# A change to a kernel

A Trainium2 kernel in raw Bass. Each change is traced through the code before it is run; then its result is given, and at the end why.

## The inputs

From the reference program:

~~~python
D_MODEL = 1024
BATCH = 1
SEQ = 2048
DEPTH = 1
CHUNK = 128
A_GROUPS = 8
A_GROUP_DIM = D_MODEL // A_GROUPS
A_WIDTH = A_GROUPS * A_GROUP_DIM
B_HEADS = 8
B_HEAD_DIM = D_MODEL // B_HEADS
B_WIDTH = B_HEADS * B_HEAD_DIM
Q_BLOCK = 128
EPS = 1e-6
IN_WIDTHS = (A_WIDTH, A_WIDTH, A_WIDTH, B_WIDTH, B_WIDTH, B_WIDTH, B_WIDTH, D_MODEL, D_MODEL)
IN_PROJ_WIDTH = sum(IN_WIDTHS)
SPLIT_POINTS = tuple(int(p) for p in np.cumsum(IN_WIDTHS)[:-1])
kernel_name = "hybrid_gmlp_stickbreaking_gated_block"
_drawn_inputs = setup_inputs
def setup_inputs(seed: int = 0) -> dict:
    key = jax.random.key(seed)
    ks = jax.random.split(key, 11)
    f32 = jnp.float32
    x = jax.random.normal(ks[0], (BATCH, SEQ, D_MODEL), f32)
    norm_in = 1.0 + 0.02 * jax.random.normal(ks[1], (DEPTH, D_MODEL), f32)
    w_in = jax.random.normal(ks[2], (DEPTH, D_MODEL, IN_PROJ_WIDTH), f32) * D_MODEL ** -0.5
    norm_v = 1.0 + 0.02 * jax.random.normal(ks[3], (DEPTH, A_WIDTH), f32)
    w_s = jax.random.normal(ks[4], (DEPTH, A_GROUPS, CHUNK, CHUNK), f32) * (0.5 * CHUNK ** -0.5)
    b_s = 1.0 + 0.02 * jax.random.normal(ks[5], (DEPTH, A_GROUPS, CHUNK), f32)
    w_o_gmlp = jax.random.normal(ks[6], (DEPTH, A_WIDTH, D_MODEL), f32) * A_WIDTH ** -0.5
    w_o_sb = jax.random.normal(ks[7], (DEPTH, B_WIDTH, D_MODEL), f32) * B_WIDTH ** -0.5
    w_out = jax.random.normal(ks[8], (DEPTH, D_MODEL, D_MODEL), f32) * D_MODEL ** -0.5
    norm_final = 1.0 + 0.02 * jax.random.normal(ks[9], (D_MODEL,), f32)
    return {"x": x, "norm_in": norm_in, "w_in": w_in, "norm_v": norm_v, "w_s": w_s,
            "b_s": b_s, "w_o_gmlp": w_o_gmlp, "w_o_sb": w_o_sb, "w_out": w_out,
            "norm_final": norm_final}
def setup_inputs(seed=0):
    import zlib
    import numpy as np
    out = dict(_drawn_inputs(seed))
    spreads = {}
    factors = {'norm_in': 5.694, 'norm_v': 8.0, 'b_s': 8.0, 'norm_final': 2.849}
    for name, (base, spread) in spreads.items():
        noise = np.random.default_rng([zlib.crc32(name.encode()), seed]).standard_normal(out[name].shape)
        drawn = base * np.exp(spread * noise) if base else spread * noise
        out[name] = __import__('jax').numpy.asarray(drawn.astype(out[name].dtype))
    for name, factor in factors.items():
        out[name] = (out[name] * factor).astype(out[name].dtype)
    return out
~~~

## The kernel

This version passes the check below. Parts that the changes do not touch are left out, as marked.

~~~python
from contextlib import ExitStack
import concourse.bass as bass
from concourse import mybir
from concourse.alu_op_type import AluOpType as ALU
ACT = mybir.ActivationFunctionType
F32 = mybir.dt.float32
F32R = mybir.dt.float32r
P = 128
D = 1024
S = 2048
KT = D // P
NT = S // P
CW = 512
NC = S // CW
HEADS = 8
GROUPS = 8
# ... lines 17 to 19 left out
WT = 2 * P
BANKS = 8
class Scope:
    def __init__(self, nc, memory, prefix):
        self.nc, self.memory, self.prefix, self.used = nc, memory, prefix, []
    def clear(self):
        self.nc.clear_and_free_semaphores(self.used)
        self.nc.all_engine_barrier()
    def sb(self, name, shape, dt=F32):
        return self.memory.enter_context(self.nc.sbuf_tensor(f"{self.prefix}_{name}", shape, dt))
    def ps(self, name, shape):
        return self.memory.enter_context(self.nc.psum_tensor(f"{self.prefix}_{name}", shape, F32))
    def sem(self, name):
        self.used.append(self.nc.alloc_semaphore(name=f"{self.prefix}_{name}"))
        return self.used[-1]
    def sems(self, name, n):
        return [self.sem(f"{name}{i}") for i in range(n)]
def wait_past(eng, sem, count):
    if not (isinstance(count, int) and count == 0):
        eng.wait_ge(sem, count)
# ... lines 40 to 43 left out
class Projection:
    def __init__(self, sc, act_hi, act_lo, banks):
        self.act_hi, self.act_lo, self.banks = act_hi, act_lo, banks
        self.stage = sc.sb("w_stage", [P, 2, KT, WT])
        self.w_hi = sc.sb("w_hi", [P, 2, KT, WT], F32R)
        self.w_lo = sc.sb("w_lo", [P, 2, KT, WT], F32R)
        self.w_loaded = sc.sems("w_loaded", 2)
        self.hi_split = sc.sems("hi_split", 2)
        self.w_ready = sc.sems("w_ready", 2)
        self.full = [sc.sems(f"full{b}_", BANKS) for b in range(2)]
        self.free = sc.sems("free", BANKS)
# ... lines 55 to 71 left out
    def multiply(self, pe, turn, b):
        pe.wait_ge(self.w_ready[b], turn + 1)
        for m in range(2):
            for c in range(NC):
                i = m * NC + c
                out, cols, ws = self.banks[i][:, :], slice(c * CW, (c + 1) * CW), slice(m * P, (m + 1) * P)
                pe.wait_ge(self.free[i], 2 * turn + b + 1)
                for k in range(KT):
                    hi, lo = self.w_hi[:, b, k, ws], self.w_lo[:, b, k, ws]
                    pe.matmul(out, hi, self.act_hi[:, k, cols], start=(k == 0), stop=False)
                    pe.matmul(out, hi, self.act_lo[:, k, cols], start=False, stop=False)
                    mm = pe.matmul(out, lo, self.act_hi[:, k, cols], start=False, stop=(k == KT - 1))
                mm.then_inc(self.full[b][i], 1)
def make_identity(pool, ident, zeroed, done):
    pool.memset(ident[:, :], 0.0).then_inc(zeroed, 1)
# ... lines 87 to 93 stand in the diff
    single = [(VA, ACT.Gelu_apprx_tanh, s["va_T"]), (Q, ACT.Copy, s["q_T"]), (K, ACT.Copy, s["k_T"]),
              (VB, ACT.Copy, s["vb_T"]), (ZB, ACT.Silu, s["zb_T"]), (GA, ACT.Sigmoid, s["ga_T"]),
              (GB, ACT.Sigmoid, s["gb_T"])]
    UZ = KT // 2
    PER = D // WT // 2
    TURNS = UZ + PER * len(single)
    with ExitStack() as memory:
        sc = Scope(nc, memory, "in")
        h_hi = sc.sb("h_hi", [P, KT, S], F32R)
        h_lo = sc.sb("h_lo", [P, KT, S], F32R)
# ... lines 104 to 110 stand in the diff
        mean_sq = sc.sb("mean_sq", [P, 2])
        inv_rms = sc.sb("inv_rms", [P, 2])
        minus_half = sc.sb("minus_half", [P, 1])
        gain_loaded, zeroed, ident_done, half_set = (
            sc.sem(n) for n in ("gain_loaded", "zeroed", "ident_done", "half_set"))
        x_loaded = sc.sems("x_loaded", 2)
        squared = sc.sems("squared", 2)
        mean_done = sc.sems("mean_done", 2)
        rms_done = sc.sems("rms_done", 2)
        scaled = sc.sems("scaled", 2)
        turned = sc.sems("turned", 2)
        hi_done = sc.sems("hi_done", 2)
        lo_done = sc.sems("lo_done", 2)
# ... lines 124 to 128 left out
        def _(sp):
# ... lines 130 to 135 left out
            with sp.Fori(1, NT // 2) as t:
                for b in range(2):
                    tile = sp.snap(2 * t + b)
                    sp.wait_ge(turned[b], t)
                    sp.dma_start(x_sb[:, b], x_t[bass.ds(tile, 1)].rearrange("a p d -> p (a d)"))\
                        .then_inc(x_loaded[b], 16)
            with sp.Fori(1, UZ) as t:
                for b in range(2):
                    u_at, z_at = sp.snap(U + (2 * t + b) * P), sp.snap(ZA + (2 * t + b) * P)
                    pj.load(sp, t, b, [(pj.stage[:, b, :, 0:P], w_k[:, :, bass.ds(u_at, P)]),
                                       (pj.stage[:, b, :, P:WT], w_k[:, :, bass.ds(z_at, P)])])
            for n, (at, _, _) in enumerate(single):
                with sp.Fori(0, PER) as t:
# ... lines 149 to 154 stand in the diff
            make_identity(pool, ident, zeroed, ident_done)
            pool.wait_ge(half_set, 1)
            with pool.Fori(0, NT // 2) as t:
                for b in range(2):
                    pool.wait_ge(mean_done[b], t + 1)
                    pool.tensor_tensor(inv_rms[:, b:b + 1], mean_sq[:, b:b + 1], minus_half[:, :],
                                       ALU.pow).then_inc(rms_done[b], 1)
# ... lines 162 to 169 left out
        def _(act):
            def sum_squares(t, b):
                act.wait_ge(x_loaded[b], 16 * t + 16)
                act.activation(o_sb[:, 2 * b:2 * b + 2].rearrange("p a c -> p (a c)"), x_sb[:, b], ACT.Square,
                               accum_out=sq_sum[:, b:b + 1]).then_inc(squared[b], 1)
# ... lines 175 to 186 left out
            last = NT // 2 - 1
# ... lines 188 to 231 left out
        def _(dve):
            def mean(t, b):
                dve.wait_ge(squared[b], t + 1)
                dve.tensor_scalar(mean_sq[:, b:b + 1], sq_sum[:, b:b + 1], 1.0 / D, EPS, ALU.mult, ALU.add)\
                    .then_inc(mean_done[b], 1)
# ... lines 237 to 260 left out
            last = NT // 2 - 1
# ... lines 262 to 270 left out
        def _(pe):
            pe.wait_ge(ident_done, 1)
            with pe.Fori(0, NT // 2) as t:
                for b in range(2):
                    pe.wait_ge(scaled[b], t + 1)
                    pe.wait_ge(lo_done[b], t + 1)
                    for k in range(KT):
                        ins = pe.transpose(banks[2 * b + k // 4][:, (k % 4) * P:(k % 4 + 1) * P],
                                           x_sb[:, b, k * P:(k + 1) * P], ident[:, :])
                    ins.then_inc(turned[b], 1)
            for b in range(2):
                pe.wait_ge(lo_done[b], NT // 2 + 1)
# ... lines 283 to 305 stand in the diff
        w_sb = sc.sb("w_sb", [P, GROUPS, P])
        wT_hi = sc.sb("wT_hi", [P, GROUPS, P], F32R)
        wT_lo = sc.sb("wT_lo", [P, GROUPS, P], F32R)
        bias = sc.sb("bias", [P, GROUPS, P])
        gain = sc.sb("gain", [P, GROUPS])
        va = sc.sb("va", [P, 2, GROUPS, P])
        uz = sc.sb("uz", [P, 2, GROUPS, P])
# ... lines 313 to 315 left out
        squares = sc.sb("squares", [P, D])
        sq_sum, mean_sq, inv_rms = (sc.sb(n, [P, 2]) for n in ("sq_sum", "mean_sq", "inv_rms"))
        minus_half = sc.sb("minus_half", [P, 1])
# ... lines 319 to 325 stand in the diff
        m_ps = sc.ps("m_ps", [P, D])
        p_ps = [sc.ps(f"p_ps{n}", [P, CW]) for n in range(4)]
# ... lines 328 to 334 stand in the diff
                "turned", "squared", "mean_done", "rms_done", "v_hi_done", "v_lo_done", "mixed", "gained",
                "biased", "y_done", "y_hi_done", "y_lo_done"))
        va_loaded, uz_loaded, gate_loaded, stored = (
            sc.sems(n, 2) for n in ("va_loaded", "uz_loaded", "gate_loaded", "stored"))
        full, gated = sc.sem("full"), sc.sem("gated")
        block = memory.enter_context(nc.Block())
        def per_two_chunks(eng, body):
            body(0, False)
# ... lines 343 to 350 stand in the diff
                first = isinstance(tile, int) and tile < 2
                if not first:
                    sp.wait_ge(turned, tile - 1)
                sp.dma_start(va[:, b], va_n[:, :, bass.ds(at, P)]).then_inc(va_loaded[b], 16)
                if not first:
                    sp.wait_ge(y_done, tile - 1)
# ... lines 357 to 373 stand in the diff
                    ats = [snap((2 * t + b + 1) * PW + n * P) for n in range(PT)]
                    wait_past(sp, stored[b], 16 * t)
                    sp.dma_start(gate[:, b], ga_k[:, :, bass.ds(at, PW)]).then_inc(gate_loaded[b], 16)
                    if not (last and b == 1):
# ... lines 378 to 383 stand in the diff
            make_identity(pool, ident, zeroed, ident_done)
            pool.wait_ge(w_loaded, 16)
            pool.affine_select(out=w_sb[:, :, :], in_=w_sb[:, :, :], compare_op=ALU.is_ge, fill=0.0, base=0,
# ... lines 387 to 399 stand in the diff
                act.wait_ge(turned, tile + 1)
                act.activation(squares[:, :], v_ps[:, :], ACT.Square,
                               accum_out=sq_sum[:, b:b + 1]).then_inc(squared, 1)
            def round_v(tile, b):
                act.wait_ge(rms_done, tile + 1)
                if not isinstance(tile, int) or tile >= 2:
                    act.wait_ge(mixed, tile - 1)
                act.activation(v_hi[:, b], v_ps[:, :], ACT.Copy, scale=inv_rms[:, b:b + 1])\
                    .then_inc(v_hi_done, 1)
            def round_y(tile, b, chunk, cb):
                act.wait_ge(y_done, tile + 1)
                if not isinstance(chunk, int) or chunk >= 2:
                    act.wait_ge(full, KT * chunk - KT)
# ... lines 413 to 423 stand in the diff
                    if not (last and b == 1):
                        nxt = PT * (chunk + 1)
                        sum_squares(nxt, 0)
                        round_v(nxt, 0)
# ... lines 428 to 438 left out
        def _(dve):
            def mean(tile, b):
                dve.wait_ge(squared, tile + 1)
                dve.tensor_scalar(mean_sq[:, b:b + 1], sq_sum[:, b:b + 1], 1.0 / D, EPS, ALU.mult,
                                  ALU.add).then_inc(mean_done, 1)
            def rest_v(tile, b):
                dve.wait_ge(v_hi_done, tile + 1)
                dve.scalar_tensor_tensor(v_lo[:, b], v_ps[:, :], inv_rms[:, b:b + 1],
                                         v_hi[:, b].bitcast(F32), ALU.mult, ALU.subtract).then_inc(v_lo_done, 1)
            def gain_mix(tile, b):
                dve.wait_ge(mixed, tile + 1)
                dve.tensor_tensor(y[:, b], m_ps[:, :].rearrange("p (g t) -> p g t", g=GROUPS),
                                  gain[:, :].unsqueeze(2).to_broadcast([P, GROUPS, P]), ALU.mult)\
                    .then_inc(gained, 1)
            def times_uz(tile, b, loads):
                dve.wait_ge(biased, tile + 1)
                dve.wait_ge(uz_loaded[b], 16 * loads)
                dve.tensor_tensor(y[:, b], y[:, b], uz[:, b], ALU.mult).then_inc(y_done, 1)
            def rest_y(tile, b, cb):
                dve.wait_ge(y_hi_done, tile + 1)
                dve.tensor_tensor(ya_lo[:, cb, :, b * P:(b + 1) * P], y[:, b],
                                  ya_hi[:, cb, :, b * P:(b + 1) * P].bitcast(F32), ALU.subtract)\
                    .then_inc(y_lo_done, 1)
            dve.wait_ge(w_hi_done, 1)
            dve.tensor_tensor(wT_lo[:, :, :].rearrange("p g t -> p (g t)"), m_ps[:, :],
# ... lines 464 to 476 stand in the diff
                    def apply_gate(k):
                        if k == 0:
# ... lines 479 to 507 left out
        def _(pe):
            def turn(tile, b, loads):
                pe.wait_ge(va_loaded[b], 16 * loads)
                wait_past(pe, v_lo_done, tile)
                for g in range(GROUPS):
                    ins = pe.transpose(v_ps[:, g * P:(g + 1) * P], va[:, b, g, :], ident[:, :])
                ins.then_inc(turned, 1)
            def mix(tile, b):
                pe.wait_ge(v_lo_done, tile + 1)
                wait_past(pe, gained, tile)
                for g in range(GROUPS):
# ... lines 519 to 521 left out
                    mm = pe.matmul(m_ps[:, gs], v_lo[:, b, gs], wT_hi[:, g], start=False, stop=True)
                mm.then_inc(mixed, 1)
            pe.wait_ge(ident_done, 1)
            pe.wait_ge(masked, 1)
            for g in range(GROUPS):
                ins = pe.transpose(m_ps[:, g * P:(g + 1) * P], w_sb[:, g, :], ident[:, :])
# ... lines 528 to 535 stand in the diff
                    chunk = 2 * t + b
                    def project(k):
                        if k == 0:
                            pe.wait_ge(y_lo_done, PT * chunk + PT)
                        if isinstance(chunk, int) and chunk == 0 and k % 2 == 0:
                            pe.wait_ge(wo_lo_done, k // 2 + 1)
# ... lines 542 to 544 left out
                        for j in range(KT):
                            pe.matmul(out, wo_hi[:, j, ks], ya_hi[:, b, j], start=(j == 0), stop=False)
                            pe.matmul(out, wo_hi[:, j, ks], ya_lo[:, b, j], start=False, stop=False)
                            mm = pe.matmul(out, wo_lo[:, j, ks], ya_hi[:, b, j], start=False, stop=(j == KT - 1))
# ... lines 549 to 558 left out
QT = CW // P
NSUP = NT // QT
ZW = CW
Z_BANKS = 3
# ... lines 563 to 568 left out
SPLITS = [("q", 0), ("q", 1), ("q", 2), ("k", 0), ("k", 1), ("q", 3), ("k", 2), ("k", 3)]
# ... lines 570 to 580 left out
def b_steps(sup):
    wide, narrow = list(range(1, QT * sup + 1)), list(reversed(range(QT * sup + 1, QT * (sup + 1))))
    order = [0]
# ... lines 584 to 591 left out
def head_order(last):
# ... lines 593 to 605 left out
    order, pending = [], []
# ... lines 607 to 621 left out
    def product():
        _, sup, kt = waiting.pop(0)
# ... lines 624 to 635 left out
def places(order):
    seen = dict.fromkeys("ZWTP", 0)
    for e in order:
        kind = {"V": "T", "B": "T"}.get(e[0], e[0])
# ... lines 640 to 646 stand in the diff
    FIRST = sum(len(z_pieces(n)) for n in range(NSUP - 1))
    W_BUFS = 4
    RESTS = 4
    assert PRODUCTS % W_BUFS == 0
    with ExitStack() as memory:
        sc = Scope(nc, memory, "att")
        ident = sc.sb("ident", [P, P])
# ... lines 654 to 660 stand in the diff
        rest = [sc.sb(f"rest{n}", [P, S + 1]) for n in range(RESTS)]
        wT_hi = [sc.sb(f"wT_hi{n}", [P, CW], F32R) for n in range(W_BUFS)]
        wT_lo = [sc.sb(f"wT_lo{n}", [P, CW], F32R) for n in range(W_BUFS)]
        zb = [sc.sb(f"zb{n}", [P, CW]) for n in range(2)]
        y = [sc.sb(f"y{n}", [P, CW]) for n in range(2)]
        z_ps = [sc.ps(f"z_ps{n}", [P, ZW]) for n in range(Z_BANKS)]
        t_ps = [sc.ps(f"t_ps{n}", [P, CW]) for n in range(T_BANKS)]
# ... lines 668 to 674 stand in the diff
        scanned = sc.sem("scanned")
        weighted = sc.sem("weighted")
        turned = sc.sem("turned")
        hi_copied, lo_copied = sc.sem("hi_copied"), sc.sem("lo_copied")
        product = sc.sem("product")
        zb_loaded, y_done, stored = (sc.sems(n, 2) for n in ("zb_loaded", "y_done", "stored"))
# ... lines 681 to 696 left out
        V_READ = max(n + 1 for n, e in enumerate(kinds) if e[0] == "V")
# ... lines 698 to 716 left out
        def _(sp):
            def load_qk(h):
                row = h * P if isinstance(h, int) else sp.snap(h * P)
                if not isinstance(h, int) or h > 0:
                    sp.wait_ge(qk_done, len(SPLITS) * h)
                sp.dma_start(q_in[:, :], s["q_T"][bass.ds(row, P), :]).then_inc(qk_loaded, 16)
                sp.dma_start(k_in[:, :], s["k_T"][bass.ds(row, P), :]).then_inc(qk_loaded, 16)
            def body(h, last):
# ... lines 725 to 730 left out
                for sup in range(NSUP):
                    n = sup % 2
                    cols = slice(sup * CW, (sup + 1) * CW)
                    wait_past(sp, y_done[n], 2 * h + sup // 2)
                    sp.dma_start(zb[n][:, :], s["zb_T"][bass.ds(row, P), cols]).then_inc(zb_loaded[n], 16)
                    if sup >= 1:
                        m = (sup - 1) % 2
                        sp.wait_ge(y_done[m], 2 * h + ((sup - 1) // 2 + 1))
                        sp.dma_start(s["yb_T"][bass.ds(row, P), (sup - 1) * CW:sup * CW], y[m][:, :])\
                            .then_inc(stored[m], 16)
# ... lines 741 to 752 stand in the diff
                sp.wait_ge(stored[n], 16 * 2 * HEADS)
        @block.gpsimd
        def _(pool):
# ... lines 756 to 775 left out
        def _(act):
# ... lines 777 to 882 left out
        def _(pe):
            def logits(i, at, width, h, n):
# ... lines 885 to 892 left out
                mm = pe.matmul(out, q_lo[:, qs], k_hi[:, ks], start=False, stop=not diagonal)
                if diagonal:
                    mm = pe.matmul(z_ps[n % Z_BANKS][:, width - P:width], ident_r[:, :], mask_r[:, :],
                                   start=False, stop=True)
                mm.then_inc(z_full, 1)
            def body(h, last):
                for e, n in places(head_order(last)):
# ... lines 900 to 903 left out
                    elif e[0] == "Z":
                        sup = e[1] // QT
# ... lines 906 to 924 left out
                    elif e[0] == "P":
                        _, sup, kt = e
# ... lines 927 to 929 left out
                        if kt == 0:
                            wait_past(pe, y_done[(sup - Y_BANKS) % 2], 2 * h + (sup - Y_BANKS) // 2 + 1)
                        ks, hi, lo = slice(kt * P, (kt + 1) * P), wT_hi[n % W_BUFS], wT_lo[n % W_BUFS]
                        pe.matmul(bank[:, c0:], v_hi[:, ks], hi[:, c0:], start=(kt == 0), stop=False)
                        pe.matmul(bank[:, c0:], v_hi[:, ks], lo[:, c0:], start=False, stop=False)
                        pe.matmul(bank[:, c0:], v_lo[:, ks], hi[:, c0:], start=False,
                                  stop=(('B', sup, kt) == b_steps(sup)[-1])).then_inc(product, 1)
            pe.wait_ge(consts, 2)
            for n, e in enumerate(early):
                if e == z_pieces(e[1] // QT)[0]:
# ... lines 940 to 950 stand in the diff
        wo_hi, wo_lo, wf_hi, wf_lo = (sc.sb(n, [P, KT, D], F32R) for n in ("wo_hi", "wo_lo", "wf_hi", "wf_lo"))
        y_in = sc.sb("y_in", [P, KT, PW])
# ... lines 953 to 970 stand in the diff
        full, gated, merged, m_hi_done, m_lo_done = (
            sc.sem(n) for n in ("full", "gated", "merged", "m_hi_done", "m_lo_done"))
        x_loaded, full_out, summed, squared, mean_done, rms_done, o_done, stored = (
# ... lines 974 to 985 stand in the diff
                return v if isinstance(v, int) else sp.snap(v)
            def load_x(c, n, tile):
# ... lines 988 to 1013 stand in the diff
        def _(pool):
            pool.memset(minus_half[:, :], -0.5).then_inc(half_set, 1)
            pool.wait_ge(half_set, 1)
            with pool.Fori(0, NPW) as c:
                for n in range(PT):
                    pool.wait_ge(mean_done[n], c + 1)
                    pool.tensor_tensor(inv_rms[:, n:n + 1], mean_sq[:, n:n + 1], minus_half[:, :],
                                       ALU.pow).then_inc(rms_done[n], 1)
        @block.scalar
        def _(act):
            def round_y(c):
                act.wait_ge(y_loaded, 16 * c + 16)
                wait_past(act, full, KT * c)
                act.activation(y_hi[:, :, :], y_in[:, :, :], ACT.Copy).then_inc(y_hi_done, 1)
            def body(c, last):
                for k in range(KT):
                    act.wait_ge(merged, KT * c + (k + 1))
                    if k == 0:
# ... lines 1032 to 1037 stand in the diff
                    act.wait_ge(summed[n], c + 1)
                    wait_past(act, stored[n], 16 * c)
                    act.activation(o_sb[:, n], x_sb[:, n], ACT.Square, accum_out=sq_sum[:, n:n + 1])\
                        .then_inc(squared[n], 1)
                for n in range(PT):
                    act.wait_ge(o_done[n], c + 1)
# ... lines 1044 to 1050 stand in the diff
            body(NPW - 1, True)
            for n in range(PT):
                act.wait_ge(stored[n], 16 * NPW)
        @block.vector
        def _(dve):
            def rest_y(c):
                dve.wait_ge(y_hi_done, c + 1)
                dve.tensor_tensor(y_lo[:, :, :], y_in[:, :, :], y_hi[:, :, :].bitcast(F32), ALU.subtract)\
                    .then_inc(y_lo_done, 1)
            def body(c, last):
                def rest_m(k):
                    dve.wait_ge(m_hi_done, KT * c + (k + 1))
                    dve.tensor_tensor(m_lo[:, k], gate[:, k], m_hi[:, k].bitcast(F32), ALU.subtract)\
                        .then_inc(m_lo_done, 1)
                dve.wait_ge(gate_loaded, 16 * c + 16)
                dve.wait_ge(pa_loaded, 16 * c + 16)
                for k in range(KT):
                    dve.wait_ge(full, KT * c + (k + 1))
                    dve.tensor_tensor(gate[:, k], p_ps[k % 4][:, 0:PW], gate[:, k], ALU.mult).then_inc(gated, 1)
                    dve.wait_ge(gated, KT * c + (k + 1))
                    dve.tensor_tensor(gate[:, k], gate[:, k], pa[:, k], ALU.add).then_inc(merged, 1)
# ... lines 1072 to 1077 stand in the diff
                    dve.wait_ge(x_loaded[n], 16 * c + 16)
                    dve.wait_ge(full_out[n], c + 1)
                    dve.tensor_tensor(x_sb[:, n], acc[n][:, :], x_sb[:, n], ALU.add).then_inc(summed[n], 1)
                    dve.wait_ge(squared[n], c + 1)
                    dve.tensor_scalar(mean_sq[:, n:n + 1], sq_sum[:, n:n + 1], 1.0 / D, EPS, ALU.mult,
                                      ALU.add).then_inc(mean_done[n], 1)
                    dve.wait_ge(rms_done[n], c + 1)
# ... lines 1085 to 1091 stand in the diff
                body(c, False)
            body(NPW - 1, True)
        @block.tensor
        def _(pe):
            def body(c):
                first = isinstance(c, int)
                pe.wait_ge(y_lo_done, c + 1)
                for k in range(KT):
                    if first and k % 2 == 0:
                        pe.wait_ge(w_lo_done, k // 2 + 1)
                    if not (first and k < 4):
                        pe.wait_ge(gated, KT * c + (k - 3))
                    out_, ks = p_ps[k % 4][:, 0:PW], slice(k * P, (k + 1) * P)
                    for j in range(KT):
                        pe.matmul(out_, wo_hi[:, j, ks], y_hi[:, j], start=(j == 0), stop=False)
# ... lines 1107 to 1137 stand in the diff
    import concourse.bacc as bacc
    from concourse.bass_utils import run_bass_kernel_spmd
    nc = bacc.Bacc("TRN2", target_bir_lowering=False, num_devices=1)
    arrays, args = {}, []
    for name in _INS:
        a = np.ascontiguousarray(inputs[name])
        arrays[f"in_{name}"] = a
        args.append(nc.dram_tensor(f"in_{name}", a.shape, mybir.dt.from_np(a.dtype), kind="ExternalInput").ap())
# ... lines 1146 to 1149 left out
~~~

## The check

Each version is built for the chip and then run in the instruction-level simulator with its race detector on. The run must end, and the outputs must be finite and agree with the reference within bounds. A version can fail by a data race, a semaphore race, a deadlock, NaN or inf, wrong values, a read of memory that it has not written, or a refusal by the build. The simulator fills memory that was never written with NaN and refuses most reads of bytes that still belong to an earlier tile. The race detector takes semaphore waits and drains, with what follows from them, as order. Queue order serves between TensorE's matmuls and transposes, except in the row-tile case below; on another engine it does not order a compute instruction's write after an earlier compute instruction's read, whatever the distance. It also counts as data races, when nothing orders them, two engines on one PSUM bank and 32-partition quadrant, reads included; two matmuls from different row tiles of one tiling mode into one bank and quadrant; and two Pool instructions in which different Q7 cores both read or both write the same 16 partitions, the cores being counted from each operand's start partition. A wait on an engine's compute instruction covers its earlier compute instructions. Most reads of SBUF or PSUM bytes last written under another tensor's name are refused, padding included.

## Change 1, to the kernel above

~~~diff
--- before.py
+++ after.py
@@ -87,7 +87,7 @@
     pool.wait_ge(zeroed, 1)
     pool.affine_select(out=ident[:, :], in_=ident[:, :], compare_op=ALU.not_equal, fill=1.0, base=0,
                        pattern=[[-1, P]], channel_multiplier=1).then_inc(done, 1)
-def norm_and_project(nc, x, norm_in, w_in, s):
+def norm_and_project(nc, x, norm_in, w_in, w_o_gmlp, s, carried):
     x_t = x.rearrange("a (t p) d -> (a t) p d", p=P)
     w_k = w_in.rearrange("a (k p) f -> p (a k) f", p=P)
     U, VA, ZA, Q, K, VB, ZB, GA, GB = (i * D for i in range(9))
@@ -104,7 +104,7 @@
         banks = [sc.ps(f"bank{i}", [P, CW]) for i in range(BANKS)]
         pj = Projection(sc, h_hi, h_lo, banks)
         o_sb = sc.sb("o_sb", [P, BANKS, CW])
-        x_sb = sc.sb("x_sb", [P, 2, D])
+        x_sb = carried.as_tiles(0)
         gain = sc.sb("gain", [P, D])
         ident = sc.sb("ident", [P, P])
         sq_sum = sc.sb("sq_sum", [P, 2])
@@ -149,6 +149,9 @@
                     for b in range(2):
                         w_at = sp.snap(at + (2 * t + b) * WT)
                         pj.load(sp, t + (UZ + n * PER), b, pj.by_rows(b, w_k, w_at))
+                if n == 0:
+                    sp.wait_ge(turned[1], NT // 2)
+                    sp.dma_start(carried.as_weights(0), w_piece(w_o_gmlp, 0)).then_inc(carried.wo_a_loaded, 16)
         @block.gpsimd
         def _(pool):
             pool.memset(minus_half[:, :], -0.5).then_inc(half_set, 1)
@@ -283,23 +286,25 @@
             with pe.Fori(0, TURNS) as t:
                 for b in range(2):
                     pj.multiply(pe, t, b)
+N_CARRIED = 3
 PW = 2 * P
 PT = PW // P
 NPW = S // PW
-def split_weight_pieces(act, dve, pieces, loaded, hi_done, lo_done):
-    for n, (stage, hi, lo) in enumerate(pieces):
-        if act is not None:
-            act.wait_ge(loaded[n % 2], 16 * (n // 2 + 1))
-            act.activation(hi, stage, ACT.Copy).then_inc(hi_done, 1)
-        if dve is not None:
-            dve.wait_ge(hi_done, n + 1)
-            dve.tensor_tensor(lo, stage, hi.bitcast(F32), ALU.subtract).then_inc(lo_done, 1)
-def gate_and_project_a(nc, norm_v, w_s, b_s, w_o_gmlp, s):
+def w_piece(w, n):
+    return w.rearrange("a (k p) f -> p (a k) f", p=P)[:, :, n * WT:(n + 1) * WT]
+def round_weights(act, pieces, n, hi_done):
+    stage, hi, _, loaded, count = pieces[n]
+    act.wait_ge(loaded, count)
+    act.activation(hi, stage, ACT.Copy).then_inc(hi_done, 1)
+def rest_weights(dve, pieces, n, hi_done, lo_done):
+    stage, hi, lo, _, _ = pieces[n]
+    dve.wait_ge(hi_done, n + 1)
+    dve.tensor_tensor(lo, stage, hi.bitcast(F32), ALU.subtract).then_inc(lo_done, 1)
+def gate_and_project_a(nc, norm_v, w_s, b_s, w_o_gmlp, s, carried):
     va_n = s["va_T"].rearrange("(g c) s -> c g s", c=P)
     uz_n = s["uz_T"].rearrange("(g c) s -> c g s", c=P)
     ga_k = s["ga_T"].rearrange("(k p) s -> p k s", p=P)
     pa_k = s["pa_T"].rearrange("(k p) s -> p k s", p=P)
-    w_k = w_o_gmlp.rearrange("a (k p) f -> p (a k) f", p=P)
     with ExitStack() as memory:
         sc = Scope(nc, memory, "a")
         ident = sc.sb("ident", [P, P])
@@ -319,7 +324,6 @@
         ya_hi = sc.sb("ya_hi", [P, 2, KT, PW], F32R)
         ya_lo = sc.sb("ya_lo", [P, 2, KT, PW], F32R)
         gate = sc.sb("gate", [P, 2, KT, PW])
-        wo_stage = sc.sb("wo_stage", [P, 2, KT, WT])
         wo_hi = sc.sb("wo_hi", [P, KT, D], F32R)
         wo_lo = sc.sb("wo_lo", [P, KT, D], F32R)
         v_ps = sc.ps("v_ps", [P, D])
@@ -328,7 +332,7 @@
         w_loaded, bias_loaded, gain_loaded, zeroed, ident_done, half_set, masked, w_turned, w_hi_done, w_done = (
             sc.sem(n) for n in ("w_loaded", "bias_loaded", "gain_loaded", "zeroed", "ident_done", "half_set",
                                 "masked", "w_turned", "w_hi_done", "w_done"))
-        wo_loaded = sc.sems("wo_loaded", 2)
+        wo_loaded = sc.sem("wo_loaded")
         wo_hi_done, wo_lo_done = sc.sem("wo_hi_done"), sc.sem("wo_lo_done")
         turned, squared, mean_done, rms_done, v_hi_done, v_lo_done, mixed, gained, biased, y_done, y_hi_done, \
             y_lo_done = (sc.sem(n) for n in (
@@ -343,8 +347,9 @@
             with eng.Fori(1, NPW // 2 - 1) as t:
                 body(t, False)
             body(NPW // 2 - 1, True)
-        wo_pieces = [(wo_stage[:, n % 2], wo_hi[:, :, n * WT:(n + 1) * WT], wo_lo[:, :, n * WT:(n + 1) * WT])
-                     for n in range(D // WT)]
+        N_WO = D // WT
+        wo_pieces = [(carried.as_weights(n % 3), wo_hi[:, :, n * WT:(n + 1) * WT], wo_lo[:, :, n * WT:(n + 1) * WT],
+                      *((wo_loaded, 16 * n) if n else (carried.wo_a_loaded, 16))) for n in range(N_WO)]
         @block.sync
         def _(sp):
             def load_tile(tile, b, at):
@@ -357,17 +362,23 @@
                 sp.dma_start(uz[:, b], uz_n[:, :, bass.ds(at, P)]).then_inc(uz_loaded[b], 16)
             def snap(x):
                 return x if isinstance(x, int) else sp.snap(x)
+            def load_wo(n):
+                if n >= 2:
+                    sp.wait_ge(wo_loaded, 16 * (n - 1))
+                if n >= 3:
+                    sp.wait_ge(wo_lo_done, n - 2)
+                sp.dma_start(wo_pieces[n][0], w_piece(w_o_gmlp, n)).then_inc(wo_loaded, 16)
+            sp.dma_start(va[:, 0], va_n[:, :, 0:P]).then_inc(va_loaded[0], 16)
             sp.dma_start(w_sb[:, :, :], w_s[0].rearrange("g t s -> t g s")).then_inc(w_loaded, 16)
-            for n in range(2):
-                load_tile(n, n, n * P)
+            sp.dma_start(va[:, 1], va_n[:, :, P:2 * P]).then_inc(va_loaded[1], 16)
             with nc.allow_non_contiguous_dma(reason="1024 gains, one to a partition"):
                 sp.dma_start(gain[:, :], norm_v[0].rearrange("(g c) -> c g", c=P)).then_inc(gain_loaded, 16)
             sp.dma_start(bias[:, :, :].rearrange("p g t -> p (g t)"),
                          b_s.rearrange("a g t -> a (g t)").to_broadcast([P, D])).then_inc(bias_loaded, 16)
-            for n, (stage, _, _) in enumerate(wo_pieces):
-                if n >= 2:
-                    sp.wait_ge(wo_lo_done, n - 1)
-                sp.dma_start(stage, w_k[:, :, n * WT:(n + 1) * WT]).then_inc(wo_loaded[n % 2], 16)
+            sp.dma_start(uz[:, 0], uz_n[:, :, 0:P]).then_inc(uz_loaded[0], 16)
+            sp.dma_start(uz[:, 1], uz_n[:, :, P:2 * P]).then_inc(uz_loaded[1], 16)
+            for n in range(1, N_WO):
+                load_wo(n)
             def body(t, last):
                 for b in range(2):
                     at = snap((2 * t + b) * PW)
@@ -378,6 +389,10 @@
                         for n in range(PT):
                             load_tile(PT * (2 * t + b + 1) + n, n, ats[n])
             per_two_chunks(sp, body)
+            sp.wait_ge(wo_lo_done, N_WO)
+            for n, name in enumerate(("q_T", "k_T")):
+                sp.dma_start(carried.buffer[n][:, :], s[name][0:P, :]).then_inc(carried.q_k_loaded, 16)
+            sp.dma_start(carried.buffer[2][:, :], s["vb_T"][0:P, :]).then_inc(carried.v_loaded, 16)
         @block.gpsimd
         def _(pool):
             pool.memset(minus_half[:, :], -0.5).then_inc(half_set, 1)
@@ -387,13 +402,21 @@
                                pattern=[[0, GROUPS], [-1, P]], channel_multiplier=1).then_inc(masked, 1)
             pool.wait_ge(half_set, 1)
             pool.wait_ge(bias_loaded, 16)
-            with pool.Fori(0, NT // 2) as t:
+            def rms(tile, b):
+                pool.wait_ge(mean_done, tile + 1)
+                pool.tensor_tensor(inv_rms[:, b:b + 1], mean_sq[:, b:b + 1], minus_half[:, :],
+                                   ALU.pow).then_inc(rms_done, 1)
+            def add_bias(tile, b):
+                pool.wait_ge(gained, tile + 1)
+                pool.tensor_tensor(y[:, b], y[:, b], bias[:, :, :], ALU.add).then_inc(biased, 1)
+            rms(0, 0)
+            rms(1, 1)
+            add_bias(0, 0)
+            add_bias(1, 1)
+            with pool.Fori(1, NT // 2) as t:
                 for b in range(2):
-                    pool.wait_ge(mean_done, 2 * t + b + 1)
-                    pool.tensor_tensor(inv_rms[:, b:b + 1], mean_sq[:, b:b + 1], minus_half[:, :],
-                                       ALU.pow).then_inc(rms_done, 1)
-                    pool.wait_ge(gained, 2 * t + b + 1)
-                    pool.tensor_tensor(y[:, b], y[:, b], bias[:, :, :], ALU.add).then_inc(biased, 1)
+                    rms(2 * t + b, b)
+                    add_bias(2 * t + b, b)
         @block.scalar
         def _(act):
             def sum_squares(tile, b):
@@ -413,11 +436,15 @@
                 act.activation(ya_hi[:, cb, :, b * P:(b + 1) * P], y[:, b], ACT.Copy).then_inc(y_hi_done, 1)
             act.wait_ge(w_turned, 1)
             act.activation(wT_hi[:, :, :].rearrange("p g t -> p (g t)"), m_ps[:, :], ACT.Copy).then_inc(w_hi_done, 1)
-            for n in range(PT):
-                sum_squares(n, n)
-                round_v(n, n)
-                round_y(n, n, 0, 0)
-            split_weight_pieces(act, None, wo_pieces, wo_loaded, wo_hi_done, None)
+            sum_squares(0, 0)
+            round_v(0, 0)
+            round_weights(act, wo_pieces, 0, wo_hi_done)
+            sum_squares(1, 1)
+            round_v(1, 1)
+            round_y(0, 0, 0, 0)
+            round_y(1, 1, 0, 0)
+            for n in range(1, N_WO):
+                round_weights(act, wo_pieces, n, wo_hi_done)
             def body(t, last):
                 for b in range(2):
                     chunk = 2 * t + b
@@ -464,13 +491,19 @@
                               wT_hi[:, :, :].rearrange("p g t -> p (g t)").bitcast(F32), ALU.subtract)\
                 .then_inc(w_done, 1)
             dve.wait_ge(gain_loaded, 16)
-            for n in range(PT):
-                mean(n, n)
-                rest_v(n, n)
-                gain_mix(n, n)
-                times_uz(n, n, 1)
-                rest_y(n, n, 0)
-            split_weight_pieces(None, dve, wo_pieces, None, wo_hi_done, wo_lo_done)
+            mean(0, 0)
+            rest_v(0, 0)
+            rest_weights(dve, wo_pieces, 0, wo_hi_done, wo_lo_done)
+            mean(1, 1)
+            rest_v(1, 1)
+            gain_mix(0, 0)
+            times_uz(0, 0, 1)
+            rest_y(0, 0, 0)
+            gain_mix(1, 1)
+            times_uz(1, 1, 1)
+            rest_y(1, 1, 0)
+            for n in range(1, N_WO):
+                rest_weights(dve, wo_pieces, n, wo_hi_done, wo_lo_done)
             def body(t, last):
                 for b in range(2):
                     chunk = 2 * t + b
@@ -528,8 +561,8 @@
             ins.then_inc(w_turned, 1)
             turn(0, 0, 1)
             pe.wait_ge(w_done, 1)
+            turn(1, 1, 1)
             mix(0, 0)
-            turn(1, 1, 1)
             mix(1, 1)
             def body(t, last):
                 for b in range(2):
@@ -640,7 +673,7 @@
         yield e, seen.get(kind)
         if kind in seen:
             seen[kind] += 1
-def attention(nc, s):
+def attention(nc, w_o_sb, s, carried):
     PIECES = sum(len(z_pieces(n)) for n in range(NSUP))
     PRODUCTS = sum(len(b_steps(n)) for n in range(NSUP))
     STEPS = NT // QT + PRODUCTS
@@ -654,7 +687,7 @@
         ident_r = sc.sb("ident_r", [P, P], F32R)
         mask = sc.sb("mask", [P, P])
         mask_r = sc.sb("mask_r", [P, P], F32R)
-        q_in, k_in, v_in = (sc.sb(n, [P, S]) for n in ("q_in", "k_in", "v_in"))
+        q_in, k_in, v_in = carried.buffer
         q_hi, q_lo, k_hi, k_lo = (sc.sb(n, [P, S], F32R) for n in ("q_hi", "q_lo", "k_hi", "k_lo"))
         v_hi, v_lo = (sc.sb(n, [P, S], F32R) for n in ("v_hi", "v_lo"))
         slot = [sc.sb(f"slot{n}", [P, (n + 1) * P]) for n in range(NT)]
@@ -668,7 +701,7 @@
         y_ps = [sc.ps(f"y_ps{n}", [P, CW]) for n in range(Y_BANKS)]
         zeroed, ident_done, mask_zeroed, mask_done, consts, ones_set = (
             sc.sem(n) for n in ("zeroed", "ident_done", "mask_zeroed", "mask_done", "consts", "ones_set"))
-        qk_loaded, v_loaded = sc.sem("qk_loaded"), sc.sem("v_loaded")
+        qk_loaded, v_loaded = carried.q_k_loaded, carried.v_loaded
         qk_hi, qk_done = sc.sem("qk_hi"), sc.sem("qk_done")
         z_full = sc.sem("z_full")
         z_read = sc.sem("z_read")
@@ -741,12 +774,15 @@
                     if sup == 0 and not last:
                         sp.wait_ge(turned, STEPS * h + V_READ)
                         sp.dma_start(v_in[:, :], s["vb_T"][bass.ds(nxt, P), :]).then_inc(v_loaded, 16)
+                    if sup == 0 and last:
+                        sp.wait_ge(qk_done, len(SPLITS) * HEADS)
+                        sp.wait_ge(turned, STEPS * h + V_READ)
+                        for n in range(N_CARRIED):
+                            sp.dma_start(carried.as_weights(n), w_piece(w_o_sb, n)).then_inc(carried.wo_b_loaded, 16)
             def store_last(h):
                 row = h * P if isinstance(h, int) else sp.snap(h * P)
                 sp.wait_ge(y_done[1], 2 * h + 2)
                 sp.dma_start(s["yb_T"][bass.ds(row, P), (NSUP - 1) * CW:], y[1][:, :]).then_inc(stored[1], 16)
-            load_qk(0)
-            sp.dma_start(v_in[:, :], s["vb_T"][0:P, :]).then_inc(v_loaded, 16)
             per_head(sp, body)
             store_last(HEADS - 1)
             for n in range(2):
@@ -940,11 +976,10 @@
                     pe.wait_ge(qk_done, splits_for(e[1] // QT))
                 logits(*e[1:], 0, n)
             per_head(pe, body)
-def merge_and_project_out(nc, x, w_o_sb, w_out, norm_final, out, s):
+def merge_and_project_out(nc, x, w_o_sb, w_out, norm_final, out, s, carried):
     x_t = x.rearrange("a (t p) d -> (a t) p d", p=P)
     out_t = out.rearrange("a (t p) d -> (a t) p d", p=P)
     yb_k, gb_k, pa_k = (s[n].rearrange("(k p) s -> p k s", p=P) for n in ("yb_T", "gb_T", "pa_T"))
-    wo_k, wf_k = (w.rearrange("a (k p) f -> p (a k) f", p=P) for w in (w_o_sb, w_out))
     HALVES = D // CW
     with ExitStack() as memory:
         sc = Scope(nc, memory, "b")
@@ -953,18 +988,18 @@
         y_hi = sc.sb("y_hi", [P, KT, PW], F32R)
         y_lo = sc.sb("y_lo", [P, KT, PW], F32R)
         gate = sc.sb("gate", [P, KT, PW])
-        pa = sc.sb("pa", [P, KT, PW])
+        pa = carried.as_weights(2)
         m_hi = sc.sb("m_hi", [P, KT, PW], F32R)
         m_lo = sc.sb("m_lo", [P, KT, PW], F32R)
-        x_sb = sc.sb("x_sb", [P, PT, D])
-        o_sb = sc.sb("o_sb", [P, PT, D])
+        x_sb = carried.as_tiles(0)
+        o_sb = carried.as_tiles(1)
         gain = sc.sb("gain", [P, D])
         sq_sum, mean_sq, inv_rms = (sc.sb(n, [P, PT]) for n in ("sq_sum", "mean_sq", "inv_rms"))
         minus_half = sc.sb("minus_half", [P, 1])
         p_ps = [sc.ps(f"p_ps{n}", [P, CW]) for n in range(4)]
         acc = [sc.ps(f"acc{n}", [P, D]) for n in range(PT)]
         gain_loaded, half_set = sc.sem("gain_loaded"), sc.sem("half_set")
-        w_loaded = sc.sems("w_loaded", 2)
+        w_loaded = sc.sem("w_loaded")
         w_hi_done, w_lo_done = sc.sem("w_hi_done"), sc.sem("w_lo_done")
         y_loaded, gate_loaded, pa_loaded = (sc.sem(n) for n in ("y_loaded", "gate_loaded", "pa_loaded"))
         y_hi_done, y_lo_done = sc.sem("y_hi_done"), sc.sem("y_lo_done")
@@ -974,12 +1009,14 @@
             sc.sems(n, PT) for n in ("x_loaded", "full_out", "summed", "squared", "mean_done", "rms_done",
                                      "o_done", "stored"))
         block = memory.enter_context(nc.Block())
-        stages = [t[:, :, :].rearrange("p a d -> p (a d)").rearrange("p (k f) -> p k f", k=KT) for t in (x_sb, o_sb)]
-        w_pieces_ = [(stages[n % 2], hi[:, :, m * WT:(m + 1) * WT], lo[:, :, m * WT:(m + 1) * WT])
-                     for n, (hi, lo, m) in enumerate([(wo_hi, wo_lo, m) for m in range(D // WT)] +
-                                                     [(wf_hi, wf_lo, m) for m in range(D // WT)])]
-        sources = [(w, m) for w in (wo_k, wf_k) for m in range(D // WT)]
-        N_PIECES = len(sources)
+        N_WO = D // WT
+        buffer_of = [*range(N_CARRIED), *((n - N_CARRIED) % 2 for n in range(N_CARRIED, 2 * N_WO))]
+        pieces = []
+        for n in range(2 * N_WO):
+            hi, lo = (wo_hi, wo_lo) if n < N_WO else (wf_hi, wf_lo)
+            cols = slice(n % N_WO * WT, (n % N_WO + 1) * WT)
+            loaded = (w_loaded, 16 * (n + 1 - N_CARRIED)) if n >= N_CARRIED else (carried.wo_b_loaded, 16 * N_CARRIED)
+            pieces.append((carried.as_weights(buffer_of[n]), hi[:, :, cols], lo[:, :, cols], *loaded))
         @block.sync
         def _(sp):
             def snap(v):
@@ -988,26 +1025,38 @@
                 wait_past(sp, o_done[n], c)
                 sp.dma_start(x_sb[:, n], x_t[bass.ds(tile, 1)].rearrange("a p d -> p (a d)"))\
                     .then_inc(x_loaded[n], 16)
-            def load_chunk(c, at):
+            def load_y(c, at):
                 wait_past(sp, y_lo_done, c)
                 sp.dma_start(y_in[:, :, :], yb_k[:, :, bass.ds(at, PW)]).then_inc(y_loaded, 16)
+            def load_gate(c, at):
                 wait_past(sp, m_lo_done, KT * c)
                 sp.dma_start(gate[:, :, :], gb_k[:, :, bass.ds(at, PW)]).then_inc(gate_loaded, 16)
+            def load_pa(c, at):
                 wait_past(sp, merged, KT * c)
                 sp.dma_start(pa[:, :, :], pa_k[:, :, bass.ds(at, PW)]).then_inc(pa_loaded, 16)
-            for n, (w, m) in enumerate(sources):
-                if n >= 2:
-                    sp.wait_ge(w_lo_done, n - 1)
-                sp.dma_start(stages[n % 2], w[:, :, m * WT:(m + 1) * WT]).then_inc(w_loaded[n % 2], 16)
-                if n == 0:
-                    load_chunk(0, 0)
+            def load_weights(n):
+                if n > N_CARRIED:
+                    sp.wait_ge(w_loaded, 16 * (n - N_CARRIED))
+                before = max(m for m in range(n) if buffer_of[m] == buffer_of[n])
+                sp.wait_ge(w_lo_done, before + 1)
+                sp.dma_start(pieces[n][0], w_piece(w_o_sb if n < N_WO else w_out, n % N_WO))\
+                    .then_inc(w_loaded, 16)
+            load_y(0, 0)
+            load_weights(N_CARRIED)
+            load_gate(0, 0)
+            sp.wait_ge(w_lo_done, N_CARRIED)
+            load_pa(0, 0)
+            for n in range(N_WO, 2 * N_WO):
+                load_weights(n)
             sp.dma_start(gain[:, :], norm_final.unsqueeze(0).to_broadcast([P, D])).then_inc(gain_loaded, 16)
-            sp.wait_ge(w_lo_done, N_PIECES)
+            sp.wait_ge(w_lo_done, 2 * N_WO)
             for n in range(PT):
                 load_x(0, n, n)
             with sp.Fori(1, NPW) as c:
                 at, tiles = snap(c * PW), [snap(PT * c + n) for n in range(PT)]
-                load_chunk(c, at)
+                load_y(c, at)
+                load_gate(c, at)
+                load_pa(c, at)
                 for n in range(PT):
                     load_x(c, n, tiles[n])
         @block.gpsimd
@@ -1032,6 +1081,10 @@
                         for n in range(PT):
                             wait_past(act, full_out[n], c)
                     act.activation(m_hi[:, k], gate[:, k], ACT.Copy).then_inc(m_hi_done, 1)
+                if isinstance(c, int) and c == 0:
+                    for n in range(N_WO, 2 * N_WO):
+                        round_weights(act, pieces, n, w_hi_done)
+                    act.wait_ge(w_lo_done, 2 * N_WO)
                 if not last:
                     round_y(c + 1)
                 for n in range(PT):
@@ -1044,7 +1097,8 @@
                     act.dma_start(out_t[bass.ds(PT * c + n, 1)].rearrange("a p d -> p (a d)"), o_sb[:, n])\
                         .then_inc(stored[n], 16)
             round_y(0)
-            split_weight_pieces(act, None, w_pieces_, w_loaded, w_hi_done, None)
+            for n in range(N_WO):
+                round_weights(act, pieces, n, w_hi_done)
             body(0, False)
             with act.Fori(1, NPW - 1) as c:
                 body(c, False)
@@ -1072,6 +1126,9 @@
                     if k >= 1:
                         rest_m(k - 1)
                 rest_m(KT - 1)
+                if isinstance(c, int) and c == 0:
+                    for n in range(N_WO, 2 * N_WO):
+                        rest_weights(dve, pieces, n, w_hi_done, w_lo_done)
                 if not last:
                     rest_y(c + 1)
                 for n in range(PT):
@@ -1085,7 +1142,8 @@
                     dve.scalar_tensor_tensor(o_sb[:, n], x_sb[:, n], inv_rms[:, n:n + 1], gain[:, :],
                                              ALU.mult, ALU.mult).then_inc(o_done[n], 1)
             rest_y(0)
-            split_weight_pieces(None, dve, w_pieces_, None, w_hi_done, w_lo_done)
+            for n in range(N_WO):
+                rest_weights(dve, pieces, n, w_hi_done, w_lo_done)
             dve.wait_ge(gain_loaded, 16)
             body(0, False)
             with dve.Fori(1, NPW - 1) as c:
@@ -1107,31 +1165,52 @@
                         pe.matmul(out_, wo_hi[:, j, ks], y_lo[:, j], start=False, stop=False)
                         mm = pe.matmul(out_, wo_lo[:, j, ks], y_hi[:, j], start=False, stop=(j == KT - 1))
                     mm.then_inc(full, 1)
-                for n in range(PT):
-                    ts = slice(n * P, (n + 1) * P)
-                    wait_past(pe, summed[n], c)
-                    for half in range(HALVES):
-                        cols = slice(half * CW, (half + 1) * CW)
-                        for k in range(KT):
-                            if (n, half) == (0, 0):
-                                pe.wait_ge(m_lo_done, KT * c + (k + 1))
-                                if first and k == 0:
-                                    pe.wait_ge(w_lo_done, N_PIECES - 2)
-                            if first and (n, half, k) == (0, 1, 0):
-                                pe.wait_ge(w_lo_done, N_PIECES)
-                            pe.matmul(acc[n][:, cols], m_hi[:, k, ts], wf_hi[:, k, cols], start=(k == 0), stop=False)
-                            pe.matmul(acc[n][:, cols], m_hi[:, k, ts], wf_lo[:, k, cols], start=False, stop=False)
-                            mm = pe.matmul(acc[n][:, cols], m_lo[:, k, ts], wf_hi[:, k, cols], start=False,
-                                           stop=(k == KT - 1))
-                    mm.then_inc(full_out[n], 1)
+                order = [(n, half) for half in range(HALVES) for n in range(PT)] if first else \
+                    [(n, half) for n in range(PT) for half in range(HALVES)]
+                for n, half in order:
+                    if half == 0:
+                        wait_past(pe, summed[n], c)
+                    if first and n == 0:
+                        pe.wait_ge(w_lo_done, N_WO + (half + 1) * N_WO // HALVES)
+                    ts, cols = slice(n * P, (n + 1) * P), slice(half * CW, (half + 1) * CW)
+                    for k in range(KT):
+                        if (n, half) == (0, 0):
+                            pe.wait_ge(m_lo_done, KT * c + (k + 1))
+                        pe.matmul(acc[n][:, cols], m_hi[:, k, ts], wf_hi[:, k, cols], start=(k == 0), stop=False)
+                        pe.matmul(acc[n][:, cols], m_hi[:, k, ts], wf_lo[:, k, cols], start=False, stop=False)
+                        mm = pe.matmul(acc[n][:, cols], m_lo[:, k, ts], wf_hi[:, k, cols], start=False,
+                                       stop=(k == KT - 1))
+                    if half == HALVES - 1:
+                        mm.then_inc(full_out[n], 1)
             turns_from_first(pe, NPW, body)
+class Carried:
+    def __init__(self, sc):
+        self.sc = sc
+        self.buffer = []
+        self.wo_a_loaded = sc.sem("wo_a_loaded")
+        self.q_k_loaded = sc.sem("q_k_loaded")
+        self.v_loaded = sc.sem("v_loaded")
+        self.wo_b_loaded = sc.sem("wo_b_loaded")
+    def add(self):
+        self.buffer.append(self.sc.sb(f"buffer{len(self.buffer)}", [P, S]))
+    def as_tiles(self, n):
+        return self.buffer[n][:, :].rearrange("p (t d) -> p t d", t=2)
+    def as_weights(self, n):
+        return self.buffer[n][:, :].rearrange("p (k f) -> p k f", k=KT)
 def hybrid_block(nc, x, norm_in, w_in, norm_v, w_s, b_s, w_o_gmlp, w_o_sb, w_out, norm_final, out):
     s = {n: nc.dram_tensor(n, [D, S], F32, kind="Internal").ap()
          for n in ("uz_T", "va_T", "q_T", "k_T", "vb_T", "zb_T", "ga_T", "gb_T", "pa_T", "yb_T")}
-    norm_and_project(nc, x, norm_in, w_in, s)
-    gate_and_project_a(nc, norm_v, w_s, b_s, w_o_gmlp, s)
-    attention(nc, s)
-    merge_and_project_out(nc, x, w_o_sb, w_out, norm_final, out, s)
+    with ExitStack() as memory:
+        sc = Scope(nc, memory, "carried")
+        carried = Carried(sc)
+        carried.add()
+        norm_and_project(nc, x, norm_in, w_in, w_o_gmlp, s, carried)
+        carried.add()
+        carried.add()
+        gate_and_project_a(nc, norm_v, w_s, b_s, w_o_gmlp, s, carried)
+        attention(nc, w_o_sb, s, carried)
+        merge_and_project_out(nc, x, w_o_sb, w_out, norm_final, out, s, carried)
+        sc.clear()
 _INS = ["x", "norm_in", "w_in", "norm_v", "w_s", "b_s", "w_o_gmlp", "w_o_sb", "w_out", "norm_final"]
 def kernel(**inputs):
     import numpy as np
~~~

### Trace

1. Hunks in order.
- `norm_and_project`: takes `w_o_gmlp` and `carried`; `x_sb` becomes a view of `carried.buffer[0]`. SP adds a wait on `turned[1]` and a DMA of weight piece 0 into it, on `wo_a_loaded`.
- `split_weight_pieces` becomes `round_weights` and `rest_weights`, each piece naming its semaphore and count.
- `gate_and_project_a`: `wo_stage` goes and `wo_loaded` becomes one semaphore. SP loads are reordered; Pool, ACT, DVE and PE prologues are reordered. Head 0's q, k and v are loaded at the end.
- `attention`: `q_in, k_in, v_in` are the carried buffers; the first loads go; the last head loads three `w_o_sb` pieces.
- `merge_and_project_out`: `pa`, `x_sb`, `o_sb` are carried views; weights are loaded in two groups, the second split inside `body(0, ...)`; PE's order of halves changes for the first chunk.
- `Carried` is new, with four semaphores that outlive the phases.

2. Space. A carried buffer is 2048 * 4 = 8 KiB per partition. The first phase swaps 8 KiB for 8 KiB. The last phase swaps `pa`, `x_sb`, `o_sb` (8 KiB each) for three buffers. Attention swaps three [P, S] tensors for three. The a-phase loses 16 KiB of `wo_stage` and holds 24 KiB carried, so it grows by 8 KiB; its total cannot be formed, since lines 313 to 315 are left out. No refusal is shown.

3. First phase: can the weight DMA overwrite live x? `sp.wait_ge(turned[1], NT // 2)` needs 8. PE increments `turned[1]` once per trip for 8 trips, and the last increment follows every transpose in PE's program order; the Trainium skill's TensorE page states that matmuls complete in program order. Each transpose waits `scaled[b]`, and the printed squares and means feed that scaling. The DMA is therefore after the printed reads. The buffer keeps one tensor name.

4. a-phase weights, four pieces in buffers 0, 1, 2, 0. Counts: piece 0 waits `wo_a_loaded` 16; pieces 1, 2, 3 wait `wo_loaded` 16, 32, 48. `load_wo(2)` waits `wo_loaded` 16 and `load_wo(3)` waits 32, so at most one load is in flight on that semaphore; the DMA page's warning about shared counts is met. Piece 3 refills buffer 0 after `wo_lo_done` 1, and that follows piece 0's rounding and rest. This closes.

5. a-phase prologue: does the new order form a cycle? PE runs `turn(0)`, waits `w_done`, then `turn(1)` waits `v_lo_done` 1. ACT runs squares 0, Pool `rms(0,0)` follows `mean(0)`, ACT `round_v(0)`, DVE `rest_v(0)` gives `v_lo_done` 1. ACT rounds piece 0 (its load was issued in the previous phase) and DVE takes its rest.
- `turn(1)` then gives `turned` 2, squares 1, mean 1, Pool `rms(1,1)`, `rest_v(1)`.
- `mix(0)` needs `v_lo_done` 1; `gain_mix(0)` gives `gained` 1; Pool `add_bias(0,0)` gives `biased` 1; `times_uz(0)` needs `uz_loaded[0]` 16, issued ahead of the weight loads.
- `mix(1)` needs `gained` 1 and `v_lo_done` 2. No cycle; `v_ps` is rewritten only after `rest_v(0)` read it.

6. a-phase to attention. SP waits `wo_lo_done` 4, then fills buffers 0, 1, 2 with q, k, v of head 0. Two DMAs add 16 each to `q_k_loaded`, as `load_qk` does for later heads; the consumers' waits on it are left out. The semaphores belong to the carried scope, so a phase clear of its own `used` list leaves them.

7. Attention, last head. SP waits `qk_done` 8 * 8 = 64 and `turned` at `STEPS * h + V_READ`, then loads three pieces, 48 on `wo_b_loaded`. The inner `for n` overwrites `n`, but it stands last in the `sup` trip and `n` is set afresh at the top. Whether `V_READ` holds for the last head's order depends on lines 570 to 621 and 681 to 696, left out; nothing printed contradicts it.

8. Last phase, buffers: `buffer_of` is 0, 1, 2, 0, 1, 0, 1, 0. Waits in `load_weights`:
- n = 3: before 0, `w_lo_done` 1.
- n = 4: `w_loaded` 16, before 1, `w_lo_done` 2.
- n = 5: `w_loaded` 32, before 3, `w_lo_done` 4.
- n = 6: `w_loaded` 48, before 4, `w_lo_done` 5.
- n = 7: `w_loaded` 64, before 5, `w_lo_done` 6.
`load_pa(0, 0)` comes after `w_lo_done` 3, so piece 2 has left buffer 2.

9. Who raises `w_lo_done` to 5? Only `rest_weights` in this phase's DVE program increments it. DVE's order is:
- `rest_y(0)`
- `for n in range(N_WO): rest_weights(...)`, bringing `w_lo_done` to 4
- `dve.wait_ge(gain_loaded, 16)`
- `body(0, False)`, where pieces 4 to 7 are taken after the `k` loop.
So the fifth increment lies behind the wait on `gain_loaded`.

10. Who raises `gain_loaded`? SP's order is `load_y(0, 0)`, `load_weights(3)`, `load_gate(0, 0)`, `sp.wait_ge(w_lo_done, N_CARRIED)`, `load_pa(0, 0)`, then `for n in range(N_WO, 2 * N_WO): load_weights(n)`, and only then `sp.dma_start(gain[:, :], ...).then_inc(gain_loaded, 16)`. Run by values: loads 4 and 5 pass at `w_lo_done` 4. Load 6 waits for 5. The gain DMA is behind it on the same sequencer and is not issued.

11. Could another engine break this? Is the gain loaded elsewhere, or its semaphore raised by Pool or ACT? The printed ACT program in `round_weights` raises `w_hi_done` only, Pool raises `half_set` and `rms_done`, and PE raises `full` and `full_out`. ACT itself waits in `body(0)` for `merged` 1, which DVE gives inside `body(0)`. PE can run up to four products and then waits for `gated`. In the old code DVE split all eight pieces before this wait, and SP needed nothing from `body(0)` to reach the gain load; moving four pieces past the wait made the cycle.

12. PE's new order in the first chunk: (0,0), (1,0), (0,1), (1,1), waiting `w_lo_done` 6 and 8. `full_out[n]` rises at half 1. This would be sound, but it is not reached.

13. Weighing: the cycle SP (`w_lo_done` 5) to DVE (`gain_loaded` 16) to SP is certain on every schedule, since both are program order on one engine each. Nothing printed in the earlier phases fails sooner; the unseen last-head order is the only open place. The forecast is a run that stops in the last phase with SP and DVE waiting on each other.

Verdict before the run: it deadlocks (chance of passing: 3 in 100).

### Result

The version deadlocked.

~~~text
DeadlockException: Deadlock detected!
simulate(): machine quiescent with 54 timeline(s) still parked — deadlock:
  core 0 I-9407: parked on SemWait { wait: SyncWait { sync_type: semaphore, id: 165, ant_name: Some("b_w_lo_done"), wait_mode: sem_ge_imm, wait_value: Some(5), wait_reg: None }, receive_overhead_ns: 0 }
  core 0 I-9462: parked on SemWait { wait: SyncWait { sync_type: semaphore, id: 184, ant_name: Some("b_mean_done0"), wait_mode: sem_ge_reg, wait_value: None, wait_reg: Some("Pool_tmp_9459") }, receive_overhead_ns: 35 }
  core 0 I-9480: parked on SemWait { wait: SyncWait { sync_type: semaphore, id: 173, ant_name: Some("b_merged"), wait_mode: sem_ge_imm, wait_value: Some(1), wait_reg: None }, receive_overhead_ns: 8 }
[cut]
~~~

## Trying a fix

Steps 9 to 11 found this fault. `b_w_lo_done` at 5 is step 8's wait for n = 6, and `b_merged` at 1 is ACT's wait in step 11; the message is then cut. The gain load must precede weight load 6; its destination is free, so only SP's order changes.

~~~diff
--- before.py
+++ after.py
@@ -1047,7 +1047,7 @@
             sp.wait_ge(w_lo_done, N_CARRIED)
             load_pa(0, 0)
+            sp.dma_start(gain[:, :], norm_final.unsqueeze(0).to_broadcast([P, D])).then_inc(gain_loaded, 16)
             for n in range(N_WO, 2 * N_WO):
                 load_weights(n)
-            sp.dma_start(gain[:, :], norm_final.unsqueeze(0).to_broadcast([P, D])).then_inc(gain_loaded, 16)
             sp.wait_ge(w_lo_done, 2 * N_WO)
             for n in range(PT):
~~~

The gain load now needs only `w_lo_done` 3, which DVE raises before it waits for the gain. DVE enters `body(0, False)`, finishes the gated products, and takes pieces 4 to 7 as SP refills buffers 0 and 1. No count or space total changes, and `gain` shares no buffer. The remaining risk is a fault behind the deadlock: reuse of buffers 0 and 1 as `x_sb` and `o_sb`, which the waits for `w_lo_done` 8 appear to cover. Chance of passing: 88 in 100.

The patched version passed the check.

The passing run confirms that the cycle is gone; the patched version was not run on a chip. The patch cures the fault and gives up only the gain load's late place in SP's queue. "The gain load must precede weight load 6" is too strong: `dve.wait_ge(gain_loaded, 16)` could instead move into the first `body`, after `rest_weights` and before the `o_sb` write that reads `gain`. The run did not try that.

## Why change 1 failed

Each engine passes its own waits in program order, as the code shows, so no wait may stand, on its engine, ahead of work that the increment it waits for needs. Before the change DVE split every piece before its gain wait, and that protected SP's late gain load. A chip (not run) would hang too: the debugging page of the Trainium skill names unsatisfiable semaphore waits as a cause.

The trace in hindsight. The forecast was right. Steps 9 and 10 decided it, and the recounted waits of step 8 (1, 2, 4, 5, 6) hold.

Step 11 holds as written: it speaks of ACT in `round_weights`. The rest of the printed ACT program also raises `y_hi_done`, `m_hi_done`, `squared` and `stored`, none of them `gain_loaded`. Step 13 is too narrow in calling the last-head order "the only open place": step 2 left the a-phase total open, and step 6 the consumers' waits.

Step 7 rested on left-out lines for `V_READ`, and step 6 on left-out consumers of `q_k_loaded`. The patched version built and passed, which settles these and the a-phase total for the check, along with the PE order of step 12.

To carry over. When work is moved past a wait on one engine, list what the increment for that wait stands behind on the issuing engine, and check that none of it needs the moved work.
